# A change to a kernel

A Trainium2 kernel in raw Bass. Each change is traced through the code before it is run; then its result is given, and at the end why.

## The inputs

From the reference program:

~~~python
D_MODEL = 1024
BATCH = 1
SEQ = 1024
DEPTH = 1
HEAD_DIM = 64
Q_BLOCK = 128
CONV_WIDTH = 3
CONV_CH = 256
DSA_HEADS = 4
IDX_HEADS = 4
IDX_DIM = 64
DSA_TOPK_MAX = 256
FOX_HEADS = 4
SWA_HEADS = 4
SWA_KV_HEADS = 2
WINDOW = 128
N_BRANCH = 4
BRANCH_WIDTH = 256
D_FF = -(-8 * D_MODEL // (3 * 256)) * 256
RMS_EPS = 1e-6
N_MOD = 6
IN_SIZES = (
    CONV_CH, CONV_CH, CONV_CH,
    DSA_HEADS * HEAD_DIM, HEAD_DIM, HEAD_DIM,
    IDX_HEADS * IDX_DIM, IDX_DIM, IDX_HEADS,
    FOX_HEADS * HEAD_DIM, FOX_HEADS * HEAD_DIM, FOX_HEADS * HEAD_DIM, FOX_HEADS,
    SWA_HEADS * HEAD_DIM, SWA_KV_HEADS * HEAD_DIM, SWA_KV_HEADS * HEAD_DIM,
    N_BRANCH * D_MODEL,
)
IN_WIDTH = sum(IN_SIZES)
kernel_name = "hybrid_gated_parallel_mixers"
_drawn_inputs = setup_inputs
def setup_inputs(seed: int = 0) -> dict:
    key = jax.random.key(seed)
    ks = jax.random.split(key, 16)
    nrm = lambda k, shape, s: jax.random.normal(k, shape, jnp.float32) * s
    return {
        "x": nrm(ks[0], (BATCH, SEQ, D_MODEL), 1.0),
        "c": nrm(ks[1], (BATCH, D_MODEL), 1.0),
        "w_ada": nrm(ks[2], (DEPTH, D_MODEL, N_MOD * D_MODEL), 0.5 * D_MODEL ** -0.5),
        "b_ada": nrm(ks[3], (DEPTH, N_MOD * D_MODEL), 0.02),
        "norm_g": 1.0 + nrm(ks[4], (DEPTH, 4, D_MODEL), 0.05),
        "w_in": nrm(ks[5], (DEPTH, D_MODEL, IN_WIDTH), D_MODEL ** -0.5),
        "conv_w": nrm(ks[6], (DEPTH, CONV_WIDTH, CONV_CH), CONV_WIDTH ** -0.5),
        "fox_bias": 2.0 + nrm(ks[7], (DEPTH, FOX_HEADS), 0.5),
        "swa_sinks": nrm(ks[8], (DEPTH, SWA_HEADS), 0.5),
        "w_branch": nrm(ks[9], (DEPTH, N_BRANCH, BRANCH_WIDTH, D_MODEL), BRANCH_WIDTH ** -0.5),
        "w_o": nrm(ks[10], (DEPTH, D_MODEL, D_MODEL), D_MODEL ** -0.5),
        "w_gate": nrm(ks[11], (DEPTH, D_MODEL, D_FF), D_MODEL ** -0.5),
        "w_up": nrm(ks[12], (DEPTH, D_MODEL, D_FF), D_MODEL ** -0.5),
        "w_down": nrm(ks[13], (DEPTH, D_FF, D_MODEL), D_FF ** -0.5),
    }
def setup_inputs(seed=0):
    import zlib
    import numpy as np
    out = dict(_drawn_inputs(seed))
    spreads = {}
    factors = {'fox_bias': 2.905, 'swa_sinks': 8.0}
    for name, (base, spread) in spreads.items():
        noise = np.random.default_rng([zlib.crc32(name.encode()), seed]).standard_normal(out[name].shape)
        drawn = base * np.exp(spread * noise) if base else spread * noise
        out[name] = __import__('jax').numpy.asarray(drawn.astype(out[name].dtype))
    for name, factor in factors.items():
        out[name] = (out[name] * factor).astype(out[name].dtype)
    return out
~~~

## The kernel

This version passes the check below. Parts that the changes do not touch are left out, as marked.

~~~python
from contextlib import ExitStack, contextmanager
import concourse.bass as bass
from concourse import mybir
F32 = mybir.dt.float32
F32R = mybir.dt.float32r
BF16 = mybir.dt.bfloat16
ALU = mybir.AluOpType
ACT = mybir.ActivationFunctionType
P = 128
D = 1024
L = 1024
KT = D // P
TT = L // P
HALF = 512
HD = 64
HEADS = 4
BW = 256
BT = BW // P
# ... lines 19 to 29 left out
VN = 456
T_IDX, T_CONV, T_FOX, T_SWA, T_AFS = 0, 3, 9, 13, 16
# ... lines 32 to 35 left out
GT = (KT + BT) * P
PIECES = (0, 3, 1, 5, 2, 4)
SLOTS = 6
OPERANDS, STEPS = 18, 14
STEP_BANK = (0, 1, 0, 1, 2, 3, 1)
STEP_NEW = (True, True, False, False, True, True, True)
WO_BANK = (0, 2, 4, 6, 2, 0, 4, 6)
NORM_BANK = (0, 4, 6, 2, 0, 2, 4, 6)
WO_TOGETHER = 3
FFN_FIRST = (0, 1, 3, 5, 2, 4)
ADA_LATE = [(chunk, k) for k in range(KT) for chunk in (2, 3, 4)] + [(2, KT)] + [(5, k) for k in range(KT + 1)]
ADA_G1, ADA_ALL = 2 * KT + 3 * KT + 1, 2 * KT + 4 * KT + 2
ADA_CUT = (0, 4, 8, 12, 16, 20, 25, 29, 34)
# ... lines 49 to 54 stand in the diff
    def mark(self, ins):
        ins.then_inc(self.sem, 1)
        self.k += 1
    def wait(self):
        self.eng.wait_ge(self.sem, self.base + self.k)
    def then_wait(self, ins):
        self.mark(ins)
        self.wait()
# ... lines 63 to 70 left out
def build(nc, x, w_z, w_v, w_gates, w_o, w_ffn, w_ada, cols, rows, per_head, consts, window_bias, distance, out):
    with ExitStack() as ctx:
        def sb(name, shape, dt=F32):
            return ctx.enter_context(nc.sbuf_tensor(name, shape, dt))
        def sem(name):
            return ctx.enter_context(nc.semaphore(name))
# ... lines 77 to 82 left out
        raw = sb("raw", [P, 2, GT])
# ... lines 84 to 86 left out
        region_b = sb("region_b", [P, 8 * L])
        region_c_at = nc.sbuf_base
        region_c = sb("region_c", [P, 2 * L])
# ... lines 90 to 96 left out
        silu_c = sb("silu_c", [P, KT])
        mod_col = sb("mod_col", [P, 4, KT])
# ... lines 99 to 104 left out
        neg = sb("neg", [P, 2, 4])
# ... lines 106 to 115 left out
        h_f = nc.alloc_sbuf_tensor_at("h_f", [P, 2, KT, L], F32, offset=h_t_at)
        w_f = nc.alloc_sbuf_tensor_at("w_f", [P, 4 * GT], F32, offset=w_t_at)
        y_f = nc.alloc_sbuf_tensor_at("y_f", [P, 2, 2, BT, L], F32, offset=y_t_at)
        ya_back = nc.alloc_sbuf_tensor_at("ya_back", [P, BT, L], F32, offset=y_t_at + BT * L * 4)
        ps = ctx.enter_context(nc.psum_tensor("ps", [P, 8, HALF], F32))
        ya_dram = nc.dram_tensor("ya_dram", (P, BT, L), F32, kind="Internal").ap()
        key_dram = nc.dram_tensor("key_dram", (HD, 2, L), F32, kind="Internal").ap()
        mix_dram = nc.dram_tensor("mix_dram", (P, KT, L), F32, kind="Internal").ap()
        x1_dram = nc.dram_tensor("x1_dram", (P, TT, D), F32, kind="Internal").ap()
        ident, tri, upper, ones, minus = (const[:, i, :] for i in range(5))
        c_col, g0_col, g2_col = col_pack[:, 0:8], col_pack[:, 8:16], col_pack[:, 16:24]
        bias_col = [col_pack[:, 24 + 8 * i:32 + 8 * i] for i in range(4)]
        conv_w = col_pack[:, 56:62].rearrange("p (c k) -> p c k", c=2)
        fox_b, sinks = head_pack[:, 0:4], head_pack[:, 4:8]
        h_hi, h_lo = h_t[:, 0], h_t[:, 1]
# ... lines 131 to 135 left out
        conv_z = region_a[:, 4 * L:4 * L + L + 2]
        vn = region_b[:, 0:TT * VN].rearrange("p (t n) -> p t n", t=TT)
        sc_at, at = {}, TT * VN
        for b in range(KB0, TT):
            sc_at[b] = region_b[:, at:at + (b + 1) * P]
# ... lines 141 to 151 stand in the diff
        sig = region_d[:, 0:HALF]
        prj = region_d[:, HALF:L]
# ... lines 154 to 156 left out
        def y_lo(buf):
            return y_t[:, buf, 1]
# ... lines 159 to 165 stand in the diff
                  T_IDX + 1: ("q", (ys[2], ys[3]), (lo_c[1], lo_c[1])),
                  T_IDX + 2: ("keys of two", (ys[4], ys[6]), (ys[5], ys[7])),
# ... lines 168 to 178 left out
        waste = w_t[:, :, :, D:GT]
        w_flat = w_t[:, :, :, :].rearrange("p a b n -> p (a b n)")
        slot_of = [w_flat[:, n * L:(n + 1) * L] for n in range(SLOTS - 1)] + [slot_c[:, :]]
        slot_hi, slot_lo = [s[:, 0:HALF] for s in slot_of], [s[:, HALF:L] for s in slot_of]
        slot_f = [w_f[:, n * L + HALF:(n + 1) * L] for n in range(SLOTS - 1)] + [region_c[:, HALF:L]]
# ... lines 184 to 198 left out
        def quarter(a, f, half):
            return a[:, f, half * HALF:(half + 1) * HALF]
        LATE = ((0, 0), (1, 0), (1, 1), (0, 1))
        PAIR = ((0, 1), (2, 0))
        def operand(n):
            if n >= 14:
                return raw_at[1 + (n - 14) % 2][:, (n - 14) // 2 * HALF:(n - 14) // 2 * HALF + HALF]
# ... lines 206 to 209 left out
            src = raw_at[b if s in (4, 5) else a]
            return src[:, HALF:L] if s in (2, 4, 6) else src[:, 0:HALF]
        def count(i, per, k, ahead=0):
            return i * per + (per * (ahead - 1) + k)
# ... lines 214 to 219 stand in the diff
        s_rows = sem("s_rows")
        s_xt = [sem(f"s_xt{t}") for t in range(TT)]
# ... lines 222 to 228 stand in the diff
        s_vw_lo = [sem("s_vw_lo0"), sem("s_vw_lo1")]
        s_silu = sem("s_silu")
        s_mod = sem("s_mod")
        s_root = sem("s_root")
        s_norm = sem("s_norm")
        s_ht = sem("s_ht")
        s_hval = sem("s_hval")
        s_hval_act = sem("s_hval_act")
        pool_order = sem("pool_order")
        s_h_hi = sem("s_h_hi")
        s_h = sem("s_h")
        s_v = sem("s_v")
# ... lines 241 to 352 left out
        def stack_parts(T):
            _, hi, lo = stacks[T]
            return list(zip(rows_of, hi, lo))
# ... lines 356 to 362 left out
        def width(T):
            return GT if gate_tiles(T) else D
        branch_buf = {"A": 0, "F": 1, "S": 0, "D": 1}
# ... lines 366 to 368 left out
        def _(sp):
            sp.dma_start(col_pack[:, :], cols).then_inc(s_pack, 16)
            sp.dma_start(head_pack[:, :], per_head).then_inc(s_pack, 16)
# ... lines 372 to 378 stand in the diff
                if T >= 2:
                    sp.wait_ge(s_w_lo, T - 1 + i * step)
# ... lines 381 to 395 stand in the diff
                    sp.wait_ge(s_z_lo, lo_halves(T_CONV))
                    for i, place in enumerate((stacks[T_IDX + 2][1][1], stacks[T_IDX + 2][2][1])):
# ... lines 398 to 426 left out
                sp.dma_start(z[:, dt], mix_dram[:, dt, :]).then_inc(s_refill[dt >= 4], 16)
            for row in range(2):
# ... lines 429 to 440 stand in the diff
            for j, m in enumerate(FFN_FIRST):
                if j == 4:
# ... lines 443 to 479 left out
        def _(pe):
# ... lines 481 to 484 left out
            def tile_half(o, slot, half, k0=0, n=KT, m_hi=h_hi, m_lo=h_lo, read=None, between=None):
                for k in range(n):
                    w = slice((k0 + k) * P, (k0 + k + 1) * P)
                    c = slice(half * HALF, (half + 1) * HALF)
                    mm = product(o, w_t[:, slot, 0, w], w_t[:, slot, 1, w], m_hi[:, k, c], m_lo[:, k, c],
                                 k == 0, k == n - 1)
                    if read is not None:
                        mm.then_inc(read, 1)
                    if between is not None:
                        between(k)
                return mm
# ... lines 496 to 502 stand in the diff
                mm.then_inc(s_ht, 1)
            def norm_x1(t):
                pe.wait_ge(s_norm, TT + t + 1)
                for k in range(KT):
                    mm = pe.matmul(ps[:, NORM_BANK[t] + k // 4, (k % 4) * P:(k % 4 + 1) * P],
# ... lines 508 to 543 stand in the diff
                    pe.wait_ge(s_z_lo, lo_halves(T - 1) + half + 1)
                tile_half(ps[:, half, :], T % 2, half).then_inc(s_z, 1)
# ... lines 546 to 549 left out
            def wo_part(t, half, k):
                hi, lo = wo_at[k]
                tok, c = slice(t * P, (t + 1) * P), slice(half * HALF, (half + 1) * HALF)
                mm = product(ps[:, WO_BANK[t] + half, :], h_hi[:, k, tok], h_lo[:, k, tok], hi[:, c], lo[:, c],
                             k == 0, k == KT - 1)
                if k == KT - 1:
                    mm.then_inc(s_z, 1)
            def wo_tokens(t):
                for half in range(2):
# ... lines 559 to 573 stand in the diff
                for r, b, h in score_units(n):
                    if r == 0:
                        pe.wait_ge(s_z_lo, lo_halves(T_CONV))
# ... lines 577 to 582 stand in the diff
                        c1 = min(c0 + HALF, (b + 1) * P)
                        mm = stack_product(logits_ps(r)[:, c0:c1], T_IDX + h // 2, idx_keys, h,
                                           slice(b * P, (b + 1) * P), slice(c0, c1))
                    mm.then_inc(s_s, 1)
            r = HEADS * (TT - KB0)
            def forget_sums(h0):
                for j in range(2):
# ... lines 590 to 592 left out
                    for c in range(2):
                        mm = pe.matmul(ps[:, 4 + 2 * j + c, :], minus, lg[j][:, c * HALF:(c + 1) * HALF],
                                       start=True, stop=True)
                    mm.then_inc(s_fp, 1)
            def logits(u):
# ... lines 598 to 602 left out
                if kind == "swa":
                    for hh in range(HEADS):
                        pp = slice((hh // 2) * HD, (hh // 2 + 1) * HD)
                        c0 = 0 if b else P
                        mm = pe.matmul(o[:, hh * 2 * P + c0:(hh + 1) * 2 * P], z[pp, hh % 2, q],
# ... lines 608 to 623 left out
                mm.then_inc(s_logit, 1)
# ... lines 625 to 754 left out
            def row_sums(j):
                for c in range(2):
                    mm = pe.matmul(ps[:, 4 + 2 * j + c, :], ones, ada_sum2[:, 3 * j, c * HALF:(c + 1) * HALF],
                                   start=True, stop=True)
                mm.then_inc(s_row_sums, 1)
            pe.wait_ge(s_ada_used, ADA_G1)
            row_sums(0)
            def column_sums(k):
                for c in range(2):
                    mm = pe.matmul(ps[:, 7, c * KT + k:c * KT + k + 1], ada_sum2[:, 1 + c, k * P:(k + 1) * P],
                                   ones[:, 0:1], start=True, stop=True)
                if k == KT - 1:
                    mm.then_inc(s_mod, 1)
            gate_tile(T_WO - 1, 1, read=s_h_read, between=column_sums)
            for k in range(KT):
# ... lines 770 to 779 left out
                else:
                    for t in range(WO_TOGETHER):
                        for half in range(2):
# ... lines 783 to 792 stand in the diff
            wo_tokens(4)
            pe.wait_ge(s_x1, 3)
# ... lines 795 to 811 left out
            def first_half(j, half):
# ... lines 813 to 820 left out
                for k in range(KT):
                    w = slice(k * P, (k + 1) * P)
                    mm = product(ps[:, 2 * up + n % 2, :], hi[:, w], lo[:, w], h_hi[:, k, c], h_lo[:, k, c],
                                 k == 0, k == KT - 1)
                mm.then_inc(s_z, 1)
            def down_product(bank, t, c):
# ... lines 827 to 831 left out
                mm.then_inc(s_y, 1)
# ... lines 833 to 890 left out
            pe.wait_ge(s_h, 4 * TT)
# ... lines 892 to 899 left out
        def _(act):
            order = Order(act, act_order)
            def split_hi(T, i=0, step=0, n=None):
                act.wait_ge(s_raw[T % 2], 16 * (T // 2 + 1) + i * (8 * step))
                if T >= 2:
                    act.wait_ge(s_z, 2 * (T - 1) + i * (2 * step))
                n = n or width(T)
                act.activation(w_t[:, T % 2, 0, 0:n], raw[:, T % 2, 0:n], ACT.Copy).then_inc(s_w_hi, 1)
            def z_half(T, half):
# ... lines 909 to 911 left out
                if T in stacks:
                    c = slice(half * HALF, (half + 1) * HALF)
# ... lines 914 to 917 left out
                    for rows_, dst, _ in stack_parts(T):
                        ins = act.activation(dst[rows_, c], ps[rows_, half, :], ACT.Copy, scale=stack_scale(T))
                    ins.then_inc(s_zf, 1)
# ... lines 921 to 925 left out
                dst, scale = z_dest(T, half)
                act.activation(dst, ps[:, half, :], ACT.Copy, scale=scale).then_inc(s_zf, 1)
            def z_group(T0, n):
                for T in range(T0, T0 + n):
                    z_half(T, 0)
# ... lines 931 to 943 stand in the diff
                return ps[:, b:b + 2, :].rearrange("p a n -> p (a n)")
            def roots(c0, c1, s):
                act.activation(root[:, c0:c1], stat[:, c0:c1], ACT.Sqrt, scale=1.0 / D,
                               bias=eps[:, 0:1]).then_inc(s, 1)
# ... lines 948 to 956 stand in the diff
                roots(t, t + 1, s_root)
            def v_out(t):
                act.wait_ge(s_v, t + 1)
# ... lines 960 to 977 stand in the diff
            order.then_wait(act.activation(lf[:, 1, :], lf[:, 1, :], ACT.Exp, scale=-1.0))
            act.activation(lf[:, 1, :], lf[:, 1, :], ACT.Ln, bias=ones[:, 0:1]).then_inc(s_fln, 1)
            z_group(T_IDX, T_CONV - T_IDX)
# ... lines 981 to 989 left out
            def group_hi(u):
# ... lines 991 to 994 left out
                dst, src = group_turned(u, y_hi(1))
                act.activation(dst, src, ACT.Copy).then_inc(s_o_hi, 1)
# ... lines 997 to 1059 left out
            def mix_hi(dt):
                act.wait_ge(s_mix, MIX0 + 6 * KT + 2 * (dt + 1))
                act.wait_ge(s_h_read, dt + 1)
                act.activation(h_hi[:, dt], z[:, dt], ACT.Copy).then_inc(s_mix_hi, 1)
# ... lines 1064 to 1070 left out
            act.activation(y_hi(0), y_s, ACT.Copy).then_inc(s_ys_hi, 1)
# ... lines 1072 to 1091 left out
            def first_split(j):
# ... lines 1093 to 1096 left out
                dst = w_t[:, T % 2, 0, 0:D] if j < 2 else wide_a[:, 2 * (j - 2)]
                act.activation(dst, raw[:, T % 2, 0:D], ACT.Copy).then_inc(s_w_hi, 1)
# ... lines 1099 to 1102 left out
                square_sum(o_banks(t).rearrange("p a (b n) -> p a b n", b=2), TT + t, waste)
                roots(TT + t, TT + t + 1, s_oroot)
            def x1_root(t):
# ... lines 1106 to 1121 stand in the diff
            for t in range(1, WO_TOGETHER):
                o_root(t)
# ... lines 1124 to 1148 left out
            def slot_split(i, n, ahead=0):
# ... lines 1150 to 1158 left out
                act.activation(slot_hi[n % SLOTS], operand(n), ACT.Copy).then_inc(s_slot_hi, 1)
            def first_term(i, g):
                act.wait_ge(s_step, count(i, STEPS, 7 * g + 1))
                act.activation(quarter(act_lo if g else act_hi, 1, 0), ps[:, 4 * g, :], ACT.Copy).then_inc(s_first, 1)
# ... lines 1163 to 1220 left out
            def t_hi(T):
                act.wait_ge(s_t_sum[T], 1)
                act.activation(t_of[T][0], t_f_of[T][1], ACT.Copy).then_inc(s_t_hi[T], 1)
# ... lines 1224 to 1249 left out
        def _(pool):
            order = Order(pool, pool_order)
            pool.memset(eps[:, :], EPS).then_inc(s_mix, 1)
            def split_lo(T, i=0, step=0, n=None):
                n = n or width(T)
                pool.wait_ge(s_w_hi, T + 1 + i * step)
                pool.tensor_tensor(w_t[:, T % 2, 1, 0:n], raw[:, T % 2, 0:n],
                                   w_t[:, T % 2, 0, 0:n].bitcast(F32), ALU.subtract).then_inc(s_w_lo, 1)
            def h_lo_part(v):
                pool.wait_ge(s_h_hi, v + 1)
                t, kh = (v // 2) % TT, v % 2
# ... lines 1261 to 1275 stand in the diff
                    pool.wait_ge(s_zf, 2 * T + 2)
                    moves = [(hi[i], hi[i], i) for i in range(2)]
# ... lines 1278 to 1280 left out
                for dst, src, i in moves:
                    pool.dma_start(dst[rows_of[1 - i]], src[rows_of[i]]).then_inc(s_moved[T], 16)
# ... lines 1283 to 1300 left out
            def gate_tile(T, dt, first, i=0):
                for half in range(2):
# ... lines 1303 to 1305 left out
                    if first:
                        pool.tensor_tensor(mix, sig, prj, ALU.mult).then_inc(s_mix, 1)
                    else:
                        order.then_wait(pool.tensor_tensor(sig, sig, prj, ALU.mult))
                        pool.tensor_tensor(mix, mix, sig, ALU.add).then_inc(s_mix, 1)
# ... lines 1311 to 1431 left out
            def first_a_lo(n):
                c = slice(n // 2 * HALF, (n // 2 + 1) * HALF)
                pool.wait_ge(s_a_hi, n + 1)
                pool.tensor_tensor(y_lo(0)[:, n % 2, c], act2[n % 2], y_hi(0)[:, n % 2, c].bitcast(F32),
                                   ALU.subtract).then_inc(s_a_lo, 1)
            for n in range(3):
                first_a_lo(n)
            for n in range(14, 18):
                c, f = (n - 14) // 2, n % 2
                pool.wait_ge(s_slot_hi, n - 13)
                pool.tensor_tensor(slot_lo[n % SLOTS], raw[:, (T_FFN + 4 + f) % 2, c * HALF:(c + 1) * HALF],
                                   slot_hi[n % SLOTS].bitcast(F32), ALU.subtract).then_inc(s_slot_lo, 1)
# ... lines 1444 to 1450 left out
            for t in range(TT - 1):
                pool.wait_ge(s_y_norm, t + 1)
                pool.tensor_tensor(x1[:, t], x1[:, t], z[:, t], ALU.add).then_inc(s_final, 1)
        @block.vector
        def _(dve):
            order = Order(dve, dve_order)
# ... lines 1457 to 1486 stand in the diff
                    dve.wait_ge(s_ht, TT + t - 1)
                dve.tensor_scalar(diag[:, t % 2, :], ident, rstd[:, col:col + 1], None, ALU.mult) \
# ... lines 1489 to 1516 stand in the diff
            dve.scalar_tensor_tensor(lf[:, 1, :], lf[:, 0, :], -1.0, lf[:, 0, :], ALU.mult, ALU.max) \
               .then_inc(s_fabs, 1)
            dve.wait_ge(s_fln, 1)
            order.then_wait(dve.scalar_tensor_tensor(lf[:, 2, :], lf[:, 0, :], 0.0, lf[:, 1, :], ALU.min,
                                                     ALU.subtract))
            def stack_lo_half(T, half):
                c = slice(half * HALF, (half + 1) * HALF)
# ... lines 1524 to 1526 left out
                for rows_, hi, lo in stack_parts(T):
                    ins = dve.scalar_tensor_tensor(lo[rows_, c], ps[rows_, half, :], stack_scale(T),
                                                   hi[rows_, c].bitcast(F32), ALU.mult, ALU.subtract)
                ins.then_inc(s_z_lo, 1)
# ... lines 1531 to 1535 left out
            def top_k(blocks, n):
                order.wait()
# ... lines 1538 to 1549 left out
            for b in range(KB0, TT):
                n = (b + 1) * P
                for h in range(HEADS):
# ... lines 1553 to 1559 left out
                    ins.then_inc(s_score, 1)
# ... lines 1561 to 1637 left out
            def biased(u):
# ... lines 1639 to 1664 left out
                dve.tensor_scalar(neg[:, s, 0:1], mx[:, s, 0:1], -1.0, None, ALU.mult).then_inc(s_neg, 1)
# ... lines 1666 to 1700 left out
            for b in range(KB0, TT):
                order.mark(dve.tensor_scalar(sc_at[b], sc_at[b], TAKEN / 2, -BIG, ALU.is_gt, ALU.mult))
            for T in range(T_DSA, T_GD):
                stack_lo(T)
            order.wait()
            dve.wait_ge(s_table, 32)
# ... lines 1707 to 1720 stand in the diff
                dve.tensor_tensor(h_lo[:, dt], z[:, dt], h_hi[:, dt].bitcast(F32), ALU.subtract).then_inc(s_mix_lo, 1)
            g_rows(1)
            dve.wait_ge(s_g_row, 2)
            def residual(t):
# ... lines 1725 to 1727 left out
                order.then_wait(dve.reciprocal(rstd[:, c:c + 1], root[:, c:c + 1]))
                order.then_wait(dve.scalar_tensor_tensor(o, o, rstd[:, c:c + 1], g_row[0], ALU.mult, ALU.mult))
                dve.tensor_tensor(x1[:, t], o, x1[:, t], ALU.add).then_inc(s_x1, 1)
            def second_norm(t):
                dve.wait_ge(s_root, TT + t + 1)
                c = 2 * TT + t
                order.then_wait(dve.reciprocal(rstd[:, c:c + 1], root[:, c:c + 1]))
# ... lines 1735 to 1747 left out
            def first_product(n):
                dve.wait_ge(s_silu2, n + 1)
                dve.wait_ge(s_z, 2 * T_FFN + 2 * n + 2)
                dve.tensor_tensor(act2[n % 2], ps[:, 2 + n % 2, :], act2[n % 2], ALU.mult).then_inc(s_a, 1)
            def t_sum(T):
                o_hi, o_lo = t_f_of[T]
                if T == 3:
                    (p_hi, p_lo), (q_hi, q_lo) = b22_f, b12_f
                    order.mark(dve.tensor_tensor(o_lo, p_lo, q_lo, ALU.subtract))
                    order.then_wait(dve.tensor_tensor(o_hi, p_hi, q_hi, ALU.subtract))
                    other = o_hi
                elif T == 2:
                    dve.wait_ge(s_t_sum[3], 1)
                    (p_hi, other), before = b11_f, t3_f[1]
                    order.then_wait(dve.tensor_tensor(o_lo, before, p_hi, ALU.add))
# ... lines 1763 to 1895 left out
    x, c, w_ada, b_ada, norm_g, w_in, conv_w, fox_bias, swa_sinks, w_branch, w_o, w_gate, w_up, w_down = (
        np.asarray(a) for a in (x, c, w_ada, b_ada, norm_g, w_in, conv_w, fox_bias, swa_sinks, w_branch, w_o,
                                w_gate, w_up, w_down))
    w_in, w_ada, b_ada, norm_g = w_in[0], w_ada[0], b_ada[0], norm_g[0]
# ... lines 1900 to 1902 left out
    a_u, a_b, a_c, d_q, d_k, d_v, d_qi, d_ki, d_wi, f_q, f_k, f_v, f_f, s_q, s_k, s_v, g = at
# ... lines 1904 to 1932 left out
    bias = b_ada.reshape(6, D)
# ... lines 1934 to 1952 left out
~~~

## The check

Each version is built for the chip and then run in the instruction-level simulator with its race detector on. The run must end, and the outputs must be finite and agree with the reference within bounds. A version can fail by a data race, a semaphore race, a deadlock, NaN or inf, wrong values, a read of memory that it has not written, or a refusal by the build. The simulator fills memory that was never written with NaN and refuses most reads of bytes that still belong to an earlier tile. The race detector takes semaphore waits and drains, with what follows from them, as order. Queue order serves between TensorE's matmuls and transposes, except in the row-tile case below; on another engine it does not order a compute instruction's write after an earlier compute instruction's read, whatever the distance. It also counts as data races, when nothing orders them, two engines on one PSUM bank and 32-partition quadrant, reads included; two matmuls from different row tiles of one tiling mode into one bank and quadrant; and two Pool instructions in which different Q7 cores both read or both write the same 16 partitions, the cores being counted from each operand's start partition. A wait on an engine's compute instruction covers its earlier compute instructions. Most reads of SBUF or PSUM bytes last written under another tensor's name are refused, padding included.

## Change 1, to the kernel above

~~~diff
--- before.py
+++ after.py
@@ -49,6 +49,7 @@
 U_FOX, U_SWA, U_DSA = 0, HEADS * TT, HEADS * TT + TT
 O_FOX, O_SWA, O_DSA = 0, 2 * TT, 3 * TT
 MIX0 = 1
+UNSHIFTED = 6
 class Order:
     def __init__(self, eng, sem):
         self.eng, self.sem, self.base, self.k = eng, sem, 0, 0
@@ -141,11 +142,15 @@
             at += (b + 1) * P
         y_tok = [region_b[:, at:at + BW], diag[:, :, :].rearrange("p a n -> p (a n)")]
         raw_v = region_b[:, TT * VN:TT * VN + KT * VN]
+        shift_early = [w_f[:, k * D:(k + 1) * D] for k in range(5)] + [raw[:, 0, 0:D], raw[:, 1, 0:D],
+                                                                        region_b[:, 2 * D:3 * D]]
         ada_raw = [region_b[:, i * D:(i + 1) * D] for i in range(3)]
         ada_sum2 = region_b[:, TT * VN:TT * VN + 4 * D].rearrange("p (c n) -> p c n", c=4)
         x1 = region_b[:, :].rearrange("p (t n) -> p t n", t=8)
         ada_sum1 = region_c[:, :].rearrange("p (c n) -> p c n", c=2)
         forget = ada_sum1
+        shift_wide = region_c[:, 0:L].rearrange("p (k n) -> p k n", k=KT)
+        h_again = [region_c[:, L + i * HALF:L + (i + 1) * HALF] for i in range(2)]
         y_s = region_c[:, :].rearrange("p (c n) -> p c n", c=BT)
         g_row = [region_c[:, 0:L], region_c[:, L:2 * L]]
         h_tmp = region_d[:, :]
@@ -159,7 +164,7 @@
         vw = y_t[:, :, :, :, :].rearrange("p a b c n -> p (a b c n)")
         vw_hi_flat, vw_lo_flat = vw[:, 0:KT * VN], vw[:, 4 * L:4 * L + KT * VN]
         vw_hi, vw_lo = (v.rearrange("p (k n) -> p k n", k=KT) for v in (vw_hi_flat, vw_lo_flat))
-        vw_half = [slice(i * KT // 2 * VN, (i + 1) * KT // 2 * VN) for i in range(2)]
+        vw_part = [slice(2 * i * VN, 2 * (i + 1) * VN) for i in range(4)]
         ys = [vw[:, i * L:(i + 1) * L] for i in range(8)]
         lo_c, lo_d = [region_c[:, i * L:(i + 1) * L] for i in range(2)], region_d[:, :]
         stacks = {T_IDX: ("q", (ys[0], ys[1]), (lo_c[0], lo_c[0])),
@@ -214,6 +219,8 @@
         def made(i, n, ahead=0):
             return count(i, OPERANDS, 4 + n + 1, ahead)
         rows_of = [slice(0, HD), slice(HD, P)]
+        def again(n):
+            return n % KT, slice(0, HALF) if n < KT else slice(HALF, UNSHIFTED * P)
         def lo_halves(T):
             return 2 * sum(t < T for t in stack_order)
         s_pack = sem("s_pack")
@@ -222,7 +229,15 @@
         s_ada = [sem(f"s_ada{i}") for i in range(3)]
         s_ada_used = sem("s_ada_used")
         s_raw = [sem("s_raw0"), sem("s_raw1")]
-        s_rawv = [sem("s_rawv0"), sem("s_rawv1")]
+        s_rawv = [sem(f"s_rawv{i}") for i in range(4)]
+        s_scale_in = [sem(f"s_scale_in{k}") for k in range(KT)]
+        s_shift_in = [sem(f"s_shift_in{k}") for k in range(KT)]
+        s_shift_wide = sem("s_shift_wide")
+        s_value_row = sem("s_value_row")
+        s_values = sem("s_values")
+        s_again_sum = sem("s_again_sum")
+        s_again_hi = sem("s_again_hi")
+        s_again = sem("s_again")
         s_w_hi = sem("s_w_hi")
         s_w_lo = sem("s_w_lo")
         s_vw_hi = sem("s_vw_hi")
@@ -372,7 +387,7 @@
             sp.dma_start(const[:, :, :], consts).then_inc(s_pack, 16)
             def ada_load(n, chunk, k):
                 if n >= 3:
-                    sp.wait_ge(s_ada_used, n - 2)
+                    sp.wait_ge(s_ada_used, 2 * KT + n - 2)
                 src = w_ada[chunk, k] if k < KT else rows[chunk // 3:chunk // 3 + 1, :].partition_broadcast(P)
                 sp.dma_start(ada_raw[n % 3], src).then_inc(s_ada[n % 3], 16)
             def tile_load(T, src, i=0, step=0):
@@ -381,15 +396,19 @@
                 sp.dma_start(raw[:, T % 2, 0:src.shape[-1]], src).then_inc(s_raw[T % 2], 16)
             def x_load(t):
                 sp.dma_start(xs[:, t], x[t * P:(t + 1) * P, :]).then_inc(s_xt[t], 16)
-            for chunk in range(2):
-                for k in range(KT):
-                    ada_load(chunk * KT + k, chunk, k)
             x_load(0)
+            for k in range(KT):
+                sp.dma_start(h_f[:, 0, k], w_ada[1, k]).then_inc(s_scale_in[k], 16)
             x_load(1)
-            for part, s in zip(vw_half, s_rawv):
+            for part, s in zip(vw_part, s_rawv):
                 sp.dma_start(raw_v[:, part], w_v[:, part]).then_inc(s, 16)
-            for t in range(2, TT):
+            x_load(2)
+            x_load(3)
+            for k in range(KT):
+                sp.dma_start(shift_early[k], w_ada[0, k]).then_inc(s_shift_in[k], 16)
+            for t in range(4, TT):
                 x_load(t)
+            sp.wait_ge(s_ada_used, 2 * KT - 1)
             for T in range(T_AFS):
                 tile_load(T, w_z[T])
                 if T == T_CONV + 2:
@@ -429,12 +448,12 @@
                 sp.dma_start(g_row[row], rows[2 + row:3 + row, :].partition_broadcast(P)).then_inc(s_rows, 16)
             for k in range(KT):
                 for late in range(ADA_CUT[k], ADA_CUT[k + 1]):
-                    ada_load(2 * KT + late, *ADA_LATE[late])
+                    ada_load(late, *ADA_LATE[late])
                 T = T_GD + 2 + k
                 tile_load(T, w_gates[3 * KT + T - T_GD] if T < T_WO else w_o[T - T_WO])
             for T in range(T_WO + 2, T_FFN):
                 tile_load(T, w_o[T - T_WO])
-            sp.wait_ge(s_mod, 4)
+            sp.wait_ge(s_mod, 6)
             sp.wait_ge(s_g_row, 2)
             for t in range(TT):
                 sp.dma_start(x1[:, t], x[t * P:(t + 1) * P, :]).then_inc(s_xt[t], 16)
@@ -496,7 +515,8 @@
             def turn_x(t):
                 pe.wait_ge(s_norm, t + 1)
                 if t >= 2:
-                    pe.wait_ge(s_hval, 2 * (t - 1))
+                    pe.wait_ge(s_hval, t - 1)
+                    pe.wait_ge(s_hval_act, t - 1)
                 for k in range(KT):
                     mm = pe.transpose(ps[:, 2 * (t % 2) + k // 4, (k % 4) * P:(k % 4 + 1) * P],
                                       xs[:, t, k * P:(k + 1) * P], ident)
@@ -508,36 +528,47 @@
                                    x1[:, t, k * P:(k + 1) * P], diag[:, t % 2, :], start=True, stop=True)
                 mm.then_inc(s_ht, 1)
             pe.wait_ge(s_pack, 48)
-            for c in range(2):
-                pe.wait_ge(s_ada_used, (c + 1) * KT)
+            def modulation(c, bank):
                 for k in range(KT):
-                    mm = pe.matmul(ps[:, 5, c * KT + k:c * KT + k + 1], ada_sum1[:, c, k * P:(k + 1) * P],
-                                   ones[:, 0:1], start=True, stop=True)
-            mm.then_inc(s_mod, 1)
+                    mm = pe.matmul(ps[:, bank, k:k + 1], ada_sum1[:, c, k * P:(k + 1) * P], ones[:, 0:1],
+                                   start=True, stop=True)
+                mm.then_inc(s_mod, 1)
             def token_major(t):
-                pe.wait_ge(s_h, 2 * (t + 1))
+                pe.wait_ge(s_h, 2 * t + (1 if t == 0 else 2))
                 if t >= 2:
                     pe.wait_ge(s_vn, t - 1)
                 c = slice(t * P, (t + 1) * P)
                 for k in range(KT):
                     if t == 0 and k == KT // 2:
-                        pe.wait_ge(s_vw_lo[1], 1)
+                        pe.wait_ge(s_h, 2)
+                    if t == 0 and k % 2 == 0:
+                        pe.wait_ge(s_vw_lo[k // 4], k // 2 % 2 + 1)
                     mm = product(ps[:, 4 + t % 2, 0:VN], h_hi[:, k, c], h_lo[:, k, c], vw_hi[:, k, :],
                                  vw_lo[:, k, :], k == 0, k == KT - 1)
                 mm.then_inc(s_v, 1)
-            for t in range(2):
-                turn_x(t)
-            pe.wait_ge(s_vw_lo[0], 1)
+            turn_x(0)
+            pe.wait_ge(s_ada_used, KT)
+            modulation(1, 5)
+            turn_x(1)
             pe.wait_ge(s_mod, 2)
-            for t in range(2, TT):
-                turn_x(t)
-                token_major(t - 2)
-            token_major(TT - 2)
-            token_major(TT - 1)
+            for t in range(TT):
+                token_major(t)
+                if t + 2 < TT:
+                    turn_x(t + 2)
+                if t + 3 == TT:
+                    pe.wait_ge(s_ada_used, 2 * KT)
+                    modulation(0, 6)
+            pe.wait_ge(s_shift_wide, 1)
+            for k in range(KT):
+                mm = pe.matmul(ps[:, 7, 0:VN], shift_wide[:, k], raw_v[:, k * VN:(k + 1) * VN], start=k == 0,
+                               stop=k == KT - 1)
+            mm.then_inc(s_value_row, 1)
             def z_half(T, half):
                 e = 2 * T + half
                 if half == 0:
                     pe.wait_ge(s_w_lo, T + 1)
+                if T == T_IDX:
+                    pe.wait_ge(s_again, KT * (half + 1))
                 if e >= 2:
                     pe.wait_ge(s_zf, e - 1)
                 if T - 1 in stacks:
@@ -559,15 +590,16 @@
                     for k in range(KT):
                         wo_part(t, half, k)
             def second_values_read(t):
-                pe.wait_ge(s_hval, 2 * TT + t + 1)
-                pe.wait_ge(s_hval_act, t + 1)
+                pe.wait_ge(s_hval, TT + t + 1)
+                pe.wait_ge(s_hval_act, TT + t + 1)
             def stack_product(o, Tq, keys_of, head, q, k):
                 i = head % 2
                 keys, keys_lo = keys_of
                 queries = stacks[Tq][1][i]
                 pe.matmul(o, queries[:, q], keys[i][:, k], start=True, stop=False)
                 return pe.matmul(o, queries[:, q], keys_lo[i][:, k], start=False, stop=True)
-            pe.wait_ge(s_hval, 2 * TT)
+            pe.wait_ge(s_hval, TT)
+            pe.wait_ge(s_hval_act, TT)
             z_group(T_IDX, T_CONV - T_IDX)
             for n in range(2 * (T_FOX - T_CONV)):
                 z_half(T_CONV + n // 2, n % 2)
@@ -577,6 +609,7 @@
                         for T in range(T_IDX, T_CONV):
                             pe.wait_ge(s_moved[T], 32)
                         pe.wait_ge(s_vn, TT)
+                        pe.wait_ge(s_values, UNSHIFTED)
                     if r >= 2:
                         pe.wait_ge(s_relu, r - 1)
                     for c0 in range(0, (b + 1) * P, HALF):
@@ -783,10 +816,10 @@
                             wo_part(t, half, k)
                 if k == KT // 2:
                     pe.wait_ge(s_ada_used, ADA_ALL)
-                    pe.wait_ge(s_mod, 4)
+                    pe.wait_ge(s_mod, 6)
                     row_sums(1)
             pe.wait_ge(s_g_row, 2)
-            pe.wait_ge(s_mod, 4)
+            pe.wait_ge(s_mod, 6)
             wo_tokens(3)
             norm_x1(0)
             pe.wait_ge(s_x1, 2)
@@ -931,13 +964,19 @@
                     z_half(T, 1)
             def h_hi_part(v):
                 t, kh = (v // 2) % TT, v % 2
-                if v < 2 * TT:
-                    act.wait_ge(s_hval, v + 1)
-                else:
-                    act.wait_ge(s_hval_act if kh else s_hval, t + 1 + (0 if kh else 2 * TT))
+                act.wait_ge(s_hval_act if kh else s_hval, v // 2 + 1)
                 act.activation(h_hi[:, 4 * kh:4 * kh + 4, t * P:(t + 1) * P],
                                h_tmp[:, kh * HALF:(kh + 1) * HALF].rearrange("p (k n) -> p k n", k=4),
                                ACT.Copy).then_inc(s_h_hi, 1)
+            def h_values(count, bank, i):
+                act.wait_ge(s_ht, count + 1)
+                if count:
+                    act.wait_ge(s_h, 2 * count)
+                for kk in range(KT // 2, KT):
+                    ins = act.activation(h_tmp[:, kk * P:(kk + 1) * P],
+                                         ps[:, bank, (kk - KT // 2) * P:(kk - KT // 2 + 1) * P], ACT.Identity,
+                                         scale=mod_col[:, i + 1, kk:kk + 1], bias=mod_col[:, i, kk:kk + 1])
+                ins.then_inc(s_hval_act, 1)
             def square_sum(src, col, squares):
                 order.then_wait(act.activation(squares, src, ACT.Square, accum_out=stat[:, col:col + 1]))
             def banks(b):
@@ -948,9 +987,9 @@
             act.wait_ge(s_pack, 48)
             act.activation(silu_c[:, :], c_col, ACT.Silu).then_inc(s_silu, 1)
             act.wait_ge(s_mix, MIX0)
-            def vw_hi_half(i):
+            def vw_hi_part(i):
                 act.wait_ge(s_rawv[i], 16)
-                act.activation(vw_hi_flat[:, vw_half[i]], raw_v[:, vw_half[i]], ACT.Copy).then_inc(s_vw_hi, 1)
+                act.activation(vw_hi_flat[:, vw_part[i]], raw_v[:, vw_part[i]], ACT.Copy).then_inc(s_vw_hi, 1)
             def x_root(t):
                 act.wait_ge(s_xt[t], 16)
                 square_sum(xs[:, t], t, banks(6))
@@ -960,18 +999,27 @@
                 act.activation(vn[:, t, :], ps[:, 4 + t % 2, 0:VN], ACT.Copy).then_inc(s_vn, 1)
             x_root(0)
             x_root(1)
-            vw_hi_half(0)
-            vw_hi_half(1)
-            x_root(2)
-            for t in range(1, TT + 1):
-                h_hi_part(2 * (t - 1))
-                h_hi_part(2 * (t - 1) + 1)
-                if t + 2 < TT:
-                    x_root(t + 2)
-                if t == 3:
-                    split_hi(0)
-                if t >= 3:
-                    v_out(t - 3)
+            vw_hi_part(0)
+            vw_hi_part(1)
+            for t in range(TT):
+                act.wait_ge(s_mod, 4 if t >= UNSHIFTED else 2)
+                h_values(t, 2 * (t % 2) + 1, 0)
+                h_hi_part(2 * t)
+                h_hi_part(2 * t + 1)
+                if t == 0:
+                    vw_hi_part(2)
+                    vw_hi_part(3)
+                    x_root(2)
+                if t + 3 < TT:
+                    x_root(t + 3)
+                if t >= 2:
+                    v_out(t - 2)
+            split_hi(0)
+            for n in range(2 * KT):
+                k, c = again(n)
+                act.wait_ge(s_v, UNSHIFTED)
+                act.wait_ge(s_again_sum, n + 1)
+                act.activation(h_hi[:, k, c], h_again[n % 2][:, 0:c.stop - c.start], ACT.Copy).then_inc(s_again_hi, 1)
             v_out(TT - 2)
             v_out(TT - 1)
             act.wait_ge(s_fabs, 1)
@@ -1106,16 +1154,8 @@
                 act.wait_ge(s_x1, t + 1)
                 square_sum(x1[:, t].rearrange("p (a b n) -> p a b n", a=2, b=2), 2 * TT + t, waste)
                 roots(2 * TT + t, 2 * TT + t + 1, s_root)
-            def h_values(t):
-                act.wait_ge(s_ht, TT + t + 1)
-                act.wait_ge(s_h, 2 * (TT + t))
-                for kk in range(KT // 2, KT):
-                    ins = act.activation(h_tmp[:, kk * P:(kk + 1) * P],
-                                         ps[:, NORM_BANK[t] + 1, (kk - KT // 2) * P:(kk - KT // 2 + 1) * P],
-                                         ACT.Identity, scale=mod_col[:, 3, kk:kk + 1], bias=mod_col[:, 2, kk:kk + 1])
-                ins.then_inc(s_hval_act, 1)
             def second_h(t):
-                h_values(t)
+                h_values(TT + t, NORM_BANK[t] + 1, 2)
                 h_hi_part(2 * (TT + t))
                 h_hi_part(2 * (TT + t) + 1)
             o_root(0)
@@ -1261,15 +1301,21 @@
                 at = (slice(None), slice(4 * kh, 4 * kh + 4), slice(t * P, (t + 1) * P))
                 pool.tensor_tensor(h_lo[at], h_tmp[:, kh * HALF:(kh + 1) * HALF].rearrange("p (k n) -> p k n", k=4),
                                    h_hi[at].bitcast(F32), ALU.subtract).then_inc(s_h, 1)
-            part = vw_half[0]
-            pool.wait_ge(s_vw_hi, 1)
-            pool.tensor_tensor(vw_lo_flat[:, part], raw_v[:, part], vw_hi_flat[:, part].bitcast(F32),
-                               ALU.subtract).then_inc(s_vw_lo[0], 1)
             for t in range(TT):
                 h_lo_part(2 * t)
                 h_lo_part(2 * t + 1)
-                if t == 2:
-                    split_lo(0)
+                if t == 0:
+                    for i in (2, 3):
+                        part = vw_part[i]
+                        pool.wait_ge(s_vw_hi, i + 1)
+                        pool.tensor_tensor(vw_lo_flat[:, part], raw_v[:, part], vw_hi_flat[:, part].bitcast(F32),
+                                           ALU.subtract).then_inc(s_vw_lo[1], 1)
+            split_lo(0)
+            for n in range(2 * KT):
+                k, c = again(n)
+                pool.wait_ge(s_again_hi, n + 1)
+                pool.tensor_tensor(h_lo[:, k, c], h_again[n % 2][:, 0:c.stop - c.start], h_hi[:, k, c].bitcast(F32),
+                                   ALU.subtract).then_inc(s_again, 1)
             def stack_moves(T):
                 kind, hi, lo = stacks[T]
                 if kind == "k":
@@ -1457,30 +1503,50 @@
             dve.wait_ge(s_pack, 48)
             dve.tensor_copy(ident_b[:, :], ident)
             order.mark(dve.tensor_copy(tri_b[:, :], tri))
-            def ada(n, k, dst):
-                dve.wait_ge(s_ada[n % 3], 16 * (n // 3 + 1))
-                src, s = ada_raw[n % 3], silu_c[:, k:k + 1] if k < KT else 1.0 / P
+            def weighted(dst, src, k):
+                s = silu_c[:, k:k + 1] if k < KT else 1.0 / P
                 if k == 0:
-                    ins = dve.tensor_scalar(dst, src, s, None, ALU.mult)
-                else:
-                    dve.wait_ge(s_ada_used, n - (2 if 2 * KT <= n < ADA_G1 else 0))
-                    ins = dve.scalar_tensor_tensor(dst, src, s, dst, ALU.mult, ALU.add)
-                ins.then_inc(s_ada_used, 1)
+                    return dve.tensor_scalar(dst, src, s, None, ALU.mult)
+                return dve.scalar_tensor_tensor(dst, src, s, dst, ALU.mult, ALU.add)
+            def ada(late, k, dst):
+                n = 2 * KT + late
+                dve.wait_ge(s_ada[late % 3], 16 * (late // 3 + 1))
+                if k:
+                    dve.wait_ge(s_ada_used, n - (2 if n < ADA_G1 else 0))
+                weighted(dst, ada_raw[late % 3], k).then_inc(s_ada_used, 1)
+            def scale_sum(k):
+                dve.wait_ge(s_scale_in[k], 16)
+                if k:
+                    dve.wait_ge(s_ada_used, k)
+                weighted(ada_sum1[:, 1], h_f[:, 0, k], k).then_inc(s_ada_used, 1)
+            def shift_sum(k):
+                dve.wait_ge(s_shift_in[k], 16)
+                if k:
+                    dve.wait_ge(s_ada_used, KT + k)
+                weighted(ada_sum1[:, 0], shift_early[k], k).then_inc(s_ada_used, 1)
             def normed_x(t):
                 dve.wait_ge(s_root, t + 1)
                 order.then_wait(dve.reciprocal(rstd[:, t:t + 1], root[:, t:t + 1]))
                 dve.tensor_scalar(xs[:, t], xs[:, t], rstd[:, t:t + 1], None, ALU.mult).then_inc(s_norm, 1)
             dve.wait_ge(s_silu, 1)
-            for chunk in range(2):
-                for k in range(KT):
-                    ada(chunk * KT + k, k, ada_sum1[:, chunk])
-            normed_x(0)
+            order.mark(dve.memset(mod_col[:, 0, :], 0.0))
+            for k in range(KT):
+                scale_sum(k)
+                if k == 2:
+                    normed_x(0)
+            normed_x(1)
+            for i in range(2):
+                part = vw_part[i]
+                dve.wait_ge(s_vw_hi, i + 1)
+                dve.tensor_tensor(vw_lo_flat[:, part], raw_v[:, part], vw_hi_flat[:, part].bitcast(F32),
+                                  ALU.subtract).then_inc(s_vw_lo[0], 1)
             def mod_columns(at, i, g):
                 dve.tensor_tensor(mod_col[:, i, :], at[:, 0:KT], bias_col[i], ALU.add)
                 order.then_wait(dve.tensor_tensor(mod_col[:, i + 1, :], at[:, KT:2 * KT], bias_col[i + 1], ALU.add))
                 return dve.scalar_tensor_tensor(mod_col[:, i + 1, :], mod_col[:, i + 1, :], 1.0, g, ALU.add, ALU.mult)
             dve.wait_ge(s_mod, 1)
-            mod_columns(ps[:, 5, :], 0, g0_col).then_inc(s_mod, 1)
+            order.then_wait(dve.tensor_tensor(mod_col[:, 1, :], ps[:, 5, 0:KT], bias_col[1], ALU.add))
+            dve.scalar_tensor_tensor(mod_col[:, 1, :], mod_col[:, 1, :], 1.0, g0_col, ALU.add, ALU.mult).then_inc(s_mod, 1)
             dve.wait_ge(s_mod, 2)
             def make_diag(t, col):
                 if t >= 2:
@@ -1489,28 +1555,43 @@
                    .then_inc(s_norm, 1)
             def h_values(count, i):
                 dve.wait_ge(s_ht, count + 1)
-                for kh in range(2 if count < TT else 1):
-                    v = 2 * count + kh
-                    if v >= 2:
-                        dve.wait_ge(s_h, v - 1)
-                    bank = (2 * (count % 2) if count < TT else NORM_BANK[count - TT]) + kh
-                    for k in range(4):
-                        kk = 4 * kh + k
-                        ins = dve.tensor_scalar(h_tmp[:, kk * P:(kk + 1) * P], ps[:, bank, k * P:(k + 1) * P],
-                                                mod_col[:, i + 1, kk:kk + 1], mod_col[:, i, kk:kk + 1],
-                                                ALU.mult, ALU.add)
-                    ins.then_inc(s_hval, 1)
-            normed_x(1)
-            for t in range(TT):
+                if count:
+                    dve.wait_ge(s_h, 2 * count - 1)
+                bank = 2 * (count % 2) if count < TT else NORM_BANK[count - TT]
+                for kk in range(KT // 2):
+                    ins = dve.tensor_scalar(h_tmp[:, kk * P:(kk + 1) * P], ps[:, bank, kk * P:(kk + 1) * P],
+                                            mod_col[:, i + 1, kk:kk + 1], mod_col[:, i, kk:kk + 1],
+                                            ALU.mult, ALU.add)
+                ins.then_inc(s_hval, 1)
+            shift_done = 0
+            for t in range(UNSHIFTED):
                 h_values(t, 0)
-                if t == 0:
-                    part = vw_half[1]
-                    dve.wait_ge(s_vw_hi, 2)
-                    dve.tensor_tensor(vw_lo_flat[:, part], raw_v[:, part], vw_hi_flat[:, part].bitcast(F32),
-                                      ALU.subtract).then_inc(s_vw_lo[1], 1)
                 if t + 2 < TT:
                     normed_x(t + 2)
+                for k in range(shift_done, min(KT, 2 * t)):
+                    shift_sum(k)
+                shift_done = min(KT, 2 * t)
+            dve.wait_ge(s_mod, 3)
+            dve.wait_ge(s_hval_act, UNSHIFTED)
+            dve.wait_ge(s_hval, UNSHIFTED)
+            dve.tensor_tensor(mod_col[:, 0, :], ps[:, 6, 0:KT], bias_col[0], ALU.add).then_inc(s_mod, 1)
+            dve.wait_ge(s_mod, 4)
+            for t in range(UNSHIFTED, TT):
+                h_values(t, 0)
+            dve.tensor_copy(shift_wide, mod_col[:, 0, :].unsqueeze(2).broadcast_to((P, KT, P))).then_inc(s_shift_wide, 1)
+            dve.wait_ge(s_h, 2 * UNSHIFTED)
+            for n in range(2 * KT):
+                k, c = again(n)
+                if n >= 2:
+                    dve.wait_ge(s_again, n - 1)
+                dve.scalar_tensor_tensor(h_again[n % 2][:, 0:c.stop - c.start], h_hi[:, k, c].bitcast(F32),
+                                         mod_col[:, 0, k:k + 1], h_lo[:, k, c].bitcast(F32), ALU.add,
+                                         ALU.add).then_inc(s_again_sum, 1)
             dve.wait_ge(s_vn, TT)
+            dve.wait_ge(s_value_row, 1)
+            for t in range(UNSHIFTED):
+                dve.tensor_tensor(vn[:, t], ps[:, 7, 0:VN], vn[:, t], ALU.add).then_inc(s_values, 1)
+            dve.wait_ge(s_values, UNSHIFTED)
             f3, fa, fe = (lf[:, i, :].rearrange("p (t h) -> p t h", t=TT) for i in (0, 1, 2))
             order.then_wait(dve.tensor_tensor(f3, vn[:, :, VFF:VFF + HEADS],
                                               fox_b.unsqueeze(1).broadcast_to((P, TT, HEADS)), ALU.add))
@@ -1707,14 +1788,14 @@
             dve.wait_ge(s_spill, 16 * (KT - 1))
             attention(U_DSA, HEADS * TT)
             for late, (chunk, k) in enumerate(ADA_LATE):
-                ada(2 * KT + late, k, ada_sum2[:, chunk - 2])
+                ada(late, k, ada_sum2[:, chunk - 2])
             dve.wait_ge(s_rows, 32)
             def g_rows(j):
                 dve.wait_ge(s_row_sums, j + 1)
                 sums = ps[:, 4 + 2 * j:6 + 2 * j, :].rearrange("p a n -> p (a n)")
                 dve.tensor_tensor(g_row[j], sums, g_row[j], ALU.mult).then_inc(s_g_row, 1)
             g_rows(0)
-            dve.wait_ge(s_mod, 3)
+            dve.wait_ge(s_mod, 5)
             mod_columns(ps[:, 7, :], 2, g2_col).then_inc(s_mod, 1)
             for dt in range(KT):
                 dve.wait_ge(s_mix_hi, dt + 1)
~~~

### Trace

1. Hunks in order.
   - `UNSHIFTED = 6` is added.
   - New views are `shift_early` (five of `w_f`, two of `raw`, `region_b[:, 2D:3D]`), `shift_wide` and `h_again` in `region_c`. `vw_half` becomes four `vw_part`.
   - `again(n)` is added. `s_rawv` goes to 4, and `s_scale_in`, `s_shift_in`, `s_shift_wide`, `s_value_row`, `s_values`, `s_again_sum`, `s_again_hi`, `s_again` are new.
   - SP: scale weights go to `h_f[:, 0, k]`, shift weights to `shift_early`, tile loads wait `s_ada_used` 15, late loads are renumbered, `s_mod` 4 becomes 6.
   - PE: `turn_x` waits two semaphores, `modulation(c, bank)` uses banks 5 and 6, `token_major`/`turn_x` are reordered, a value-row product goes to bank 7, and `z_half`/scores get new waits.
   - ACT: it computes the upper half of h in both norms, splits four vw parts, and rewrites `h_hi`.
   - Pool: vw parts 2 and 3, rewritten `h_lo`.
   - DVE: a zero shift for tiles 0 to 5, late shift sums, re-added shift, `vn` plus the value row.

2. Do the new views fit? `w_f` has 4·GT = 4·1280 = 5120 columns, exactly five rows of 1024. `raw[:, i, 0:D]` fits in 1280. `region_b` columns 2048 to 3071 lie below `raw_v` (3648 to 7295). `again`: n 0 to 7 covers columns 0:512, n 8 to 15 covers 512:768, the six unshifted tiles. `h_f` and `w_f` are DMA-written and DVE-read under their own names.

3. Is scale data in `h_f` overwritten too early? ACT's first `h_hi` write follows `act.wait_ge(s_mod, 2)`. That value comes from DVE after PE's `modulation(1, 5)`, which waits `s_ada_used` 8. All eight reads are over.

4. Is shift data overwritten too early? DVE's trips are t=0 none, t=1 k 0,1, t=2 k 2,3, t=3 k 4,5, t=4 k 6,7. SP waits for 2·8−1 = 15, which covers k 0 to 6, hence `w_f` and both raw buffers, before tile 0 arrives; `split_hi(0)` writes `w_t` only after that load. k=7 lies over `vn` rows 4 (1824 to 2279), 5 and 6. `v_out(4)` runs on ACT trip 6, behind `s_mod` 4, which DVE posts after shift_sum(7). Rows 2 and 3 end at 1824. No overlap in time remains.

5. `s_mod`: PE 1, DVE 2, PE 3 (PE waited 2), DVE 4, PE 5 in `column_sums`, DVE 6. PE's fifth increment follows `s_shift_wide`, which DVE posts after 4. The later waits for 5 and 6 agree, and no increments compete.

6. Does the start run through? PE does turn_x(0) (norm 1, on DVE after scale_sum(2)), modulation, turn_x(1) (norm 2). DVE's vw parts need ACT's parts 0 and 1, which depend only on DMA, ACT's own earlier work and Pool's first `memset`. ACT trip 0 needs `s_mod` 2 and `s_ht` 1, then makes parts 2 and 3 and x_root(2). PE's token_major(0) waits `s_h` 1, then at k=4 `s_h` 2, and vw counts [0]: 1, 2 and [1]: 1, 2. Each `vw_part[i]` is k=2i, 2i+1, so each wait names its part.

7. Middle trip t=3: turn_x(5) waits norm 6, `s_hval` 4 and `s_hval_act` 4; token_major(3) waits `s_vn` 2, posted on ACT trip 3 after `s_ht` 4, already issued. Trip 5: turn_x(7) needs norm 8, from DVE after h_values(5), root 8 having come on ACT trip 4. Then `s_ada_used` 16 is met and modulation(0, 6) runs. DVE posts 4, and both engines do tiles 6 and 7. token_major(7) needs `s_vn` 6, ACT trip 7. SP issued x loads 4 to 7 before its wait for 15. No cycle is found.

8. PSUM conflicts? ACT's `banks(6)` squares use 6 and 7. The last is x_root(7), and modulation(0, 6) follows turn_x(7), whose norm 8 needed root 8. DVE reads bank 6 after `s_mod` 3. The value row opens bank 7 later, and PE waits `s_values` 6 before scores. h_values uses the even bank on DVE and the odd on ACT, so the Trainium skill's PSUM page rule by bank and quadrant is kept. Bank 5's modulation is read before PE passes `s_mod` 2.

9. `h_tmp` halves: DVE at count waits `s_h` 2·count−1 (previous lower half consumed), ACT waits 2·count (upper half). For the second norm, `v // 2 + 1` gives TT+t+1 on both semaphores, and `second_values_read` uses the same numbers. ACT's new Identity uses `[P, 1]` scale and bias, legal.

10. `mod_col[:, 0]` zero: the memset is marked, and normed_x(0)'s wait covers it; ACT is covered by `s_mod` 2. The overwrite waits `s_hval_act` 6 and `s_hval` 6, so DVE's own earlier reads are ordered too. Tiles 6 and 7 wait for 4.

11. Re-added shift: DVE sums `h_hi + shift + h_lo` after `s_h` 12. ACT writes `h_hi` only after `s_v` 6 and `s_again_sum` n+1, so PE's token reads and DVE's read are over. Pool writes `h_lo` after `s_again_hi`. Buffer n%2 is rewritten after `s_again` n−1, the completion of n−2. `z_half(T_IDX)` waits 8 for half 0 and 16 for half 1. ACT's v_out(6), (7) stand behind this loop, but nothing in it needs `s_vn` 7 or 8. No deadlock.

12. Region C: `shift_wide` covers `ada_sum1[:, 0]`, released by `s_mod` 3; `h_again` covers sum 1, released by `s_mod` 1. Later `lo_c[0]` is written by DVE after `s_value_row`; `lo_c[1]` belongs to an index tile whose PE products follow `s_again` 16. The wait line in `stack_lo_half` is left out.

13. Value row: `shift_wide[:, k]` repeats shift over 128 columns, `raw_v` still holds full fp32 weights, and every output row is the sum of shift times weight. Bank 7 takes 456 ≤ 512 columns, both operands fp32. `sc_at` overlies `raw_v`, but DVE writes scores after `s_value_row`. Adding it to `vn` 0 to 5 once is right; 6 and 7 already had shift. DVE's add has one PSUM input, and `s_values` 6 is awaited before `f3`. Another `vn` reader waiting only `s_vn` would race; such lines, if any, are left out.

14. Late ada: `late % 3` counts restart with the semaphore fresh; late=3 waits 17, the completion of late 0. n=40 waits 38, its chunk's last at n=37. The total is 50 = ADA_ALL. The first three loads have no wait of their own; the former 14 to 16 were already met long before, and what shields `vn` is left out. Twenty-four semaphores are added against the 256 on the core, of which some are reserved; the sum cannot be formed.

15. Weighing: every printed access closes. The riskiest new access is the in-place rewrite of `h_hi` under earlier PE readers, closed by `act.wait_ge(s_v, UNSHIFTED)` with `s_again_sum`. Residual doubt lies in unseen `vn` readers, the semaphore total and slight rounding changes before top-k. The forecast is a pass.

Verdict before the run: it passes the check (chance of passing: 84 in 100).

### Result

The version passed the check. It also gave the right result on a Trainium2 chip.

## Why change 1 passed

A near version deadlocked:

~~~text
DeadlockException: Deadlock detected!
simulate(): machine quiescent with 9 timeline(s) still parked — deadlock:
  Core 0: SP waits for DVE, DVE waits for SP.
  The program has branches, so an instruction said to be still to come may never run.
  Core 0: SP is stuck at I-213 (DMACopy, kernel.py:392): s_ada_used (Sem113) is 16 and must be >= 17. DVE I-9411 (TensorScalarPtr, kernel.py:1509) would add 1, but DVE is stuck at it; 33 more instructions would add to it.
[cut]
~~~

From that version to this one:

~~~diff
--- before.py
+++ after.py
@@ -610,5 +610,5 @@
                             pe.wait_ge(s_moved[T], 32)
                         pe.wait_ge(s_vn, TT)
-                        pe.wait_ge(s_values, 1)
+                        pe.wait_ge(s_values, UNSHIFTED)
                     if r >= 2:
                         pe.wait_ge(s_relu, r - 1)
@@ -1591,8 +1591,6 @@
             dve.wait_ge(s_value_row, 1)
             for t in range(UNSHIFTED):
-                ins = dve.tensor_tensor(vn[:, t], ps[:, 7, 0:VN], vn[:, t], ALU.add)
-                order.mark(ins)
-            order.wait()
-            dve.tensor_copy(neg[:, 0, 0:1], vn[:, 0, 0:1]).then_inc(s_values, 1)
+                dve.tensor_tensor(vn[:, t], ps[:, 7, 0:VN], vn[:, t], ALU.add).then_inc(s_values, 1)
+            dve.wait_ge(s_values, UNSHIFTED)
             f3, fa, fe = (lf[:, i, :].rearrange("p (t h) -> p t h", t=TT) for i in (0, 1, 2))
             order.then_wait(dve.tensor_tensor(f3, vn[:, :, VFF:VFF + HEADS],
@@ -1791,5 +1789,5 @@
             attention(U_DSA, HEADS * TT)
             for late, (chunk, k) in enumerate(ADA_LATE):
-                ada(2 * KT + late, k, ada_sum2[:, chunk - 2])
+                ada(late, k, ada_sum2[:, chunk - 2])
             dve.wait_ge(s_rows, 32)
             def g_rows(j):
~~~

The place most easily broken is the renumbered late stream. `ada` now adds the offset itself, `n = 2 * KT + late`, and takes its slot and count from the bare index: `dve.wait_ge(s_ada[late % 3], 16 * (late // 3 + 1))`. SP's `ada_load(late, *ADA_LATE[late])` uses the same bare index. The call `ada(late, k, ada_sum2[:, chunk - 2])` keeps them in step: late 0 waits for 16 on `s_ada[0]`, which the first load gives.

The near version still called `ada(2 * KT + late, ...)`, so the offset entered twice. Its first trip passes 16 and waits for 16·(5+1) = 96 on `s_ada[1]`. SP can issue only loads 0, 1 and 2 freely, so `s_ada[1]` stands at 16. Load 3 waits for `s_ada_used` 2·8+3−2 = 17, which is SP at I-213. The count is 16, and the next increment is DVE's I-9411, a TensorScalarPtr, the k = 0 form. The message's one plus 33 more are the 34 entries of `ADA_LATE`. The message does not name DVE's semaphore, but at k = 0 the wait on `s_ada` is the only one in `ada`, so it is `s_ada[1]` at 96.

The deciding rule comes from the code: loader and consumer must index the three slots alike. The message confirms the cycle.

The trace in hindsight. The forecast was right. Step 14 decided it: "`late % 3` counts restart", with SP's wait of 17 for late 3 and the total of 50, both of which recount correctly. It did not work out DVE's first wait at the call (16 on `s_ada[0]`), and step 15 ranked the `h_hi` rewrite as riskier.

The result settles the doubts over unseen `vn` readers, the semaphore total, `stack_lo_half`'s omitted wait, what shields `vn` from the first three late loads, and rounding before top-k, for this version and these inputs. Steps 12, 13 and 14 left those points on omitted lines, except the rounding, which step 15 raised. The separate chip run also gave the right result.

To carry over. When a change moves an index offset from a helper's callers into the helper, recompute the first wait at each call site and compare it with the loads that the producer can issue before its own first blocking wait.
